# A change to a kernel

A Trainium2 kernel in raw Bass. Each change is traced through the code before it is run; then its result is given, and at the end why.

## The inputs

From the reference program:

~~~python
D_MODEL = 1024
BATCH = 1
SEQ = 256
DEPTH = 2
GRID_W = 64
CTX_LEN = 256
D_CONV = 512
CONV_K = 31
D_SSD = 512
SSD_HEADDIM = 64
SSD_HEADS = D_SSD // SSD_HEADDIM
SSD_GROUPS = 2
SSD_STATE = 128
SSD_CONV_K = 5
SSD_CHUNK = 128
D_BC = SSD_GROUPS * SSD_STATE
D_XBC = D_SSD + 2 * D_BC
D_MIX = D_CONV + D_SSD
D_IN = 2 * D_CONV + D_SSD + D_XBC + 2 * SSD_HEADS
MOE_GROUPS = 4
MOE_PER_GROUP = 4
N_EXPERTS = MOE_GROUPS * MOE_PER_GROUP
MOE_TOPK = 2
EXPERT_FF = 256
RMS_EPS = 1e-6
LN_EPS = 1e-5
DEPTH_2 = 4
CHUNK = 64
N_MIXERS = 3
EPS = 1e-6
N_FOX = (DEPTH_2 + 2) // 3
N_S5 = (DEPTH_2 + 1) // 3
N_POOL = DEPTH_2 // 3
FOX_HEADS = 16
FOX_HEAD_DIM = D_MODEL // FOX_HEADS
Q_BLOCK = 128
FOX_IN = 3 * D_MODEL + FOX_HEADS
FORGET_BIAS_CENTER = 3.0
S5_GROUP = 16
S5_GROUPS = D_MODEL // S5_GROUP
S5_STATE = 64
S5_DT_MIN = 1e-3
S5_DT_MAX = 1e-1
POOL_WINDOWS = (2, 4, 8, 16)
POOL_GROUPS = len(POOL_WINDOWS)
POOL_WIDTH = D_MODEL // POOL_GROUPS
F32 = jnp.float32
def setup_inputs(seed=0):
    out = dict(first_inputs(seed))
    for name, value in second_inputs(seed + 1).items():
        if name != "x":
            out[name + "_2"] = value
    return out
def setup_inputs(seed=0):
    import zlib
    import numpy as np
    out = dict(_drawn_inputs(seed))
    spreads = {}
    factors = {'g_mix': 3.019,
     'conv_ln_g': 5.606,
     'conv_ln_b': 5.427,
     'ssd_conv_b': 7.797,
     'd_skip': 64.0,
     'ssd_norm_g': 8.363,
     'b_router_group': 39.857,
     'b_router_expert': 27.828,
     's5_a_re_2': 64.0,
     's5_b_re_2': 2.92,
     's5_b_im_2': 2.849,
     's5_c_re_2': 2.9,
     's5_c_im_2': 2.858,
     'pool_b_2': 8.0,
     'g_ffn': 4.906,
     'conv_b': 2.727}
    for name, (base, spread) in spreads.items():
        noise = np.random.default_rng([zlib.crc32(name.encode()), seed]).standard_normal(out[name].shape)
        drawn = base * np.exp(spread * noise) if base else spread * noise
        out[name] = jnp.asarray(drawn.astype(out[name].dtype))
    for name, factor in factors.items():
        out[name] = (out[name] * factor).astype(out[name].dtype)
    return out
~~~

## The kernel

This version passes the check below. Parts that the changes do not touch are left out, as marked.

~~~python
import math
from contextlib import ExitStack
import numpy as np
import concourse.bass as bass
import concourse.mybir as mybir
ALU = mybir.AluOpType
ACT = mybir.ActivationFunctionType
AX = mybir.AxisListType
F32 = mybir.dt.float32
BF16 = mybir.dt.bfloat16
F32R = mybir.dt.float32r
I32 = mybir.dt.int32
# ... lines 13 to 23 left out
HEADS = 8
# ... lines 25 to 138 left out
def program(nc, dram, out, known):
# ... lines 140 to 151 left out
    def at(name, key=None):
        return sem(name), known.get((name, key), 1)
# ... lines 154 to 161 left out
    with ctx:
# ... lines 163 to 178 left out
        wide = sb("wide", [4160])
# ... lines 180 to 511 left out
        def _(pe):
# ... lines 513 to 581 left out
                for j, ch in enumerate(W_IN_ORDER):
                    tok = slice(0, 2 * T) if l == 0 or 12 <= ch < 18 else slice(0, T)
                    groups.append((lambda bank, tok=tok: bank[:, tok], by_column(SB3, HT_r, tok, j % 2)))
                groups.append((lambda bank: bank[:], by_column(SB3, HT_r, slice(0, 2 * T), 0)))
                project(("win", l), groups, [0, 1, 2, 3, 4, 5], lambda c: at("normed", (("mix", l), c)),
                        lambda j: at(*win_taken(l, j)))
                narrow_turned(("win", l), 16, 6, 0, 2 * TB).then_inc(*done("dt_raw", l))
            def ssd(l, s, full):
                o = s * T
                da = dts[:, 5, :, :]
                b0, b1 = 2 * s, 2 * s + 1
                for c in range(KC):
                    pe.wait_ge(*at("ssd_in", (l, c)))
                for b in range(TB):
                    for c in range(4):
                        i = nc.tensor.transpose(ps[6 + b][:, c * P:c * P + P],
                                                HT[:, c, o + b * P:o + b * P + P], ident)
                    i.then_inc(*done("x_tok", (l, s, b)))
                pe.wait_ge(*at("x_tok_sb", (l, s, 0)))
                for b in range(TB):
                    for g in range(2):
                        i = nc.tensor.transpose(ps[6][:, (2 * b + g) * P:(2 * b + g + 1) * P],
                                                HT[:, 4 + g, o + b * P:o + b * P + P], ident)
                i.then_inc(*done("b_tok", (l, s)))
                pe.wait_ge(*at("da", l))
                pe.wait_ge(*at("x_tok_sb", (l, s, 1)))
                ac = ps[7]
                mm(ac[:, 0:8], up, da[:, b0, 0:8], start=True, stop=True)
                mm(ac[:, 16:24], one, da[:, b0, 0:8], start=True, stop=False)
                mm(ac[:, 16:24], up, da[:, b1, 0:8], start=False, stop=True)
                mm(ac[:, 24:32], lo, da[:, b1, 8:16], start=True, stop=True)
                mm(ac[:, 8:16], lo, da[:, b0, 8:16], start=True, stop=False)
                mm(ac[:, 8:16], one, da[:, b1, 8:16], start=False, stop=True)
                mm(ac[:, 32:48], one, da[:, b0, :], start=True, stop=False)
                mm(ac[:, 32:48], one, da[:, b1, :], start=False, stop=True).then_inc(*done("acum", (l, s)))
                if full:
                    for g in range(2):
                        pe.wait_ge(*(at("b_tok_sb", (l, s)) if g == 0 else at("acum_sb", (l, s))))
                        for b in range(TB):
                            i = mm(ps[6 + g][:, b * T:b * T + T], HT[:, 4 + g, o + b * P:o + b * P + P],
                                   HT[:, 6 + g, o:o + T], start=True, stop=True)
                        i.then_inc(*done("scores", (l, s, g)))
                if s == 1:
                    pe.wait_ge(*at("xw", l))
                    pe.wait_ge(*at("b_tok_sb", (l, s)))
                    for g in range(2):
                        if full:
                            pe.wait_ge(*at("scores_sb", (l, s, g)))
                        for b in range(TB):
                            i = mm(ps[6 + g][:], btok[:, b, g, :], xw[:, b, :, g * T:g * T + T],
                                   start=b == 0, stop=b == TB - 1)
                        i.then_inc(*done("states", (l, g)))
                if not full:
                    return
                def decay(h):
                    f, b = ps[2 * (h % 2)], ps[2 * (h % 2) + 1]
                    if h >= 2:
                        pe.wait_ge(*at("decayed", (l, s, h - 2)))
                    for n in range(2):
                        mm(f[:], r(dar[:, n, b0, h:h + 1]).to_broadcast([P, P]), r(fw), start=n == 0, stop=True, skip_group_check=True)
                        mm(f[:, 2 * P:], r(dar[:, n, b1, h:h + 1]).to_broadcast([P, P]), r(fw[:, 0:2 * P]), start=False, stop=True, skip_group_check=True)
                    fm = f[:].rearrange("p (a m c) -> p a m c", a=2, m=2)[:, :, 1, :]
                    mm(fm, identb, mask_f.unsqueeze(1).to_broadcast([P, 2, P]), start=False, stop=True, skip_group_check=True)
                    for n in range(2):
                        mm(b[:], r(dar[:, n, b1, 8 + h:9 + h]).to_broadcast([P, P]), r(bw), start=n == 0, stop=True, skip_group_check=True)
                        mm(b[:, 0:2 * P], r(dar[:, n, b0, 8 + h:9 + h]).to_broadcast([P, P]), r(bw[:, 2 * P:]), start=False, stop=True, skip_group_check=True)
                    bm = b[:].rearrange("p (a m c) -> p a m c", a=2, m=2)[:, :, 0, :]
                    mm(bm, identb, mask_b.unsqueeze(1).to_broadcast([P, 2, P]), start=False, stop=True, skip_group_check=True)\
                        .then_inc(*done("decay", (l, s, h)))
                def outputs(h):
                    c, q = h // 2, (h % 2) * HD
                    if h % 2 == 0 and c >= 2:
                        pe.wait_ge(*at("y_taken", (l, s, c - 2)))
                    pe.wait_ge(*at("mix_sb", (l, s, h)))
                    y = ps[4 + c % 2][q:q + HD, 0:T]
                    mm(y, xtok[:, 0, h * HD:h * HD + HD], mix0[:, h % 2, :], start=True, stop=False)
                    i = mm(y, xtok[:, 1, h * HD:h * HD + HD], mix1[:, h % 2, :], start=False, stop=s == 1)
                    if s == 0:
                        g, w = h // 4, (h % 4) * HD
                        mm(y, h0[:, g, 0, w:w + HD], off_f[:, h % 2, :], start=False, stop=False)
# ... lines 662 to 670 stand in the diff
                    pe.wait_ge(*ready(c))
                    i = mm(ps[bank][:, 0:tok.stop - tok.start], k("mean512"), src(c), start=c == 0, stop=c == 3)
                i.then_inc(*done("mean4", name))
            def wout(l, tok):
                groups = [(lambda bank: bank[:, 0:tok.stop], by_column(HT_r, MIX_r, tok, j % 2)) for j in range(KC)]
                project(("wout", l), groups, [0, 1, 2, 3], lambda c: at("mixed", (l, c)),
                        lambda j: at("res_dve", (("wout", l), j)))
            def router(l, blocks):
                narrow(("rt", l), MIX_r, HT_r, slice(0, blocks * P), lambda c: at("normed", (("ffn", l), c)))
            def tokens(l, blocks):
                for b in range(blocks):
                    if b >= 2:
                        pe.wait_ge(*at("h_tok", (l, b - 2)))
                    t = slice(b * P, b * P + P)
                    for c in range(KC):
                        o = ps[2 * (b % 2) + c // 4][:, (c % 4) * P:(c % 4) * P + P]
                        mm(o, MIX_r[:, c, t], ident, start=True, stop=False)
                        i = mm(o, HT_r[:, c, t], ident, start=False, stop=True)
                    i.then_inc(*done("h_turned", (l, b)))
                    if b == 0:
                        narrow_turned(("rt", l), ROUTES, 6, 0, blocks).then_inc(*done("logits", l))
                pe.wait_ge(*at("picks", l))
                for b in range(blocks):
                    o = ps[6][:, 128 + EXPERTS * b:128 + EXPERTS * b + EXPERTS]
                    for b2 in range(b + 1):
                        mm(o, up if b2 == b else one, picked[:, b2, :], start=b2 == 0, stop=b2 == b)
                for b in range(blocks):
                    i = mm(ps[6][:, 256:256 + EXPERTS], one, picked[:, b, :], start=b == 0, stop=b == blocks - 1)
                i.then_inc(*done("ranks", l))
            def experts(name, blocks):
                c0, d0, slices = SPLIT_AT[name], DOWN_AT[name], PER_BLOCK * blocks
                split0, raw0, hid0, taken0 = (base(x, name) for x in ("x_split", "hid_raw", "hidden", "out_taken"))
                loop_base("x_turned", name, blocks)
                loop_base("hid_turned", name, slices)
                def turn_rows(b, g):
                    pe.wait_ge(rows_loaded(name, b), 16 * (b // 2 + 1) + 16 * g)
                    if split0 or b or not isinstance(g, int):
                        pe.wait_ge(sem("x_split"), split0 + b + RING // 2 * g)
                    for c in range(KC):
                        i = nc.tensor.transpose(ps[6 + c // 4][:, (c % 4) * P:(c % 4) * P + P],
                                                xrows[:, b % 2, c * P:c * P + P], ident)
                    i.then_inc(sem("x_turned"), 1)
                def gate_up(j, g, half):
                    b = j // 2
                    wh, wl = low_ready(c0 + j, g)
                    pe.wait_ge(sem("x_split"), split0 + b + 1 + RING // 2 * g)
                    for c in range(half * KC // 2, (half + 1) * KC // 2):
                        a = slice(c * TCOLS, c * TCOLS + TCOLS)
                        i = mm3(ps[4 + j % 2][:, 0:TCOLS], (r(xT[:, b % 2, 0, c, :]), r(xT[:, b % 2, 1, c, :])),
                                (wh[:, a], wl[:, a]), c == 0, c == KC - 1)
                    if half:
                        i.then_inc(sem("tile_free"), 1)
                def turn_hidden(j, g):
                    pe.wait_ge(sem("hid_raw"), raw0 + j + 1 + RING * g)
                    nc.tensor.transpose(ps[4 + j % 2][:, TCOLS:TCOLS + P], hrows[:, j % 2, :], ident).then_inc(sem("hid_turned"), 1)
                def down(j, g):
                    d, b = d0 + j, j // 2
                    if j % 2 == 0 and (taken0 or b >= 2 or not isinstance(g, int)):
                        pe.wait_ge(sem("out_taken"), taken0 + b - 1 + RING // 2 * g)
                    pe.wait_ge(sem("down_low_dve"), d + 1 + RING * g)
                    pe.wait_ge(sem("down_low_pool"), d + 1 + RING * g)
                    pe.wait_ge(sem("hidden"), hid0 + j + 1 + RING * g)
                    dh, dl = r(dhigh[d % HIGH][:]), r(dring_r[d % RING][:])
                    h = (r(hid[:, j % 2, 0, 0:P]), r(hid[:, j % 2, 1, 0:P]))
                    for n in range(2):
                        a = slice(n * D // 2, (n + 1) * D // 2)
                        i = mm3(ps[2 * (b % 2) + n][:], h, (dh[:, a], dl[:, a]), j % 2 == 0, j % 2 == 1)
                    i.then_inc(sem("down_free"), 1)
                def one(j, g):
                    if j % 2 == 0 and j // 2 + 1 < blocks:
                        turn_rows(j // 2 + 1, g)
                    if j + 1 < slices:
                        gate_up(j + 1, g, 0)
                    turn_hidden(j, g)
                    if j + 1 < slices:
                        gate_up(j + 1, g, 1)
                    down(j, g)
                turn_rows(0, 0)
                gate_up(0, 0, 0)
                gate_up(0, 0, 1)
# ... lines 751 to 966 left out
        def _(act):
# ... lines 968 to 1007 left out
                    act.wait_ge(*ready(2 * p + 1))
                    act_fn(sq[:, 2 * p:2 * p + 2, tok], XT[:, 2 * p:2 * p + 2, tok], ACT.Square)\
                        .then_inc(*done("squares", (n, p)))
            def root(n, tok):
                act.wait_ge(*at("mean_square", n))
                act_fn(rms[:, 0:tok.stop], ps[7][:, 0:tok.stop], ACT.Sqrt, bias=k("eps6")).then_inc(*done("root", n))
            def split_high(n, dst, src, bias, streams):
                for c in range(KC):
                    for s in range(streams):
                        act.wait_ge(*at("scaled", (n, c, s)))
                        o, i = r(dst[:, c, s * T:s * T + T]), src[:, c, s * T:s * T + T]
                        i = nc.scalar.copy(o, i) if bias is None else act_fn(o, i, ACT.Identity, bias=bias(c, s))
                        i.then_inc(*done("norm_high", (n, c, s)))
            def narrow(name, bank, n, tokens):
                act.wait_ge(*proj_at(name, LONE[name[0]]))
                nc.scalar.copy(narrow_sb[0:n, 0:tokens], bank[0:n, 0:tokens]).then_inc(*done("narrow_sb", name))
            def win(l):
                streams = 1 if l == DEPTH - 1 else 2
                for j, ch in enumerate(W_IN_ORDER):
                    if ch >= 4:
                        act.wait_ge(*proj_at(("win", l), j))
                    if ch < 4:
                        pass
                    elif ch < 8:
                        if ch >= 6:
                            act.wait_ge(*at("gated", (l, ch - 6)))
                        act_fn(sig[:, ch % 2, 0:streams * T], ps[j % 6][:, 0:streams * T], ACT.Sigmoid)\
                            .then_inc(*done("win_act", (l, j)))
                    elif ch < 12:
                        act_fn(zs[:, ch - 8, 0:streams * T], ps[j % 6][:, 0:streams * T], ACT.Silu)\
                            .then_inc(*done("win_act", (l, j)))
                    else:
                        if ch == 12:
                            act.wait_ge(*at("wide_zero", l))
                        n = 2 if ch < 18 else streams
                        act_fn(xbc[:, ch - 12, 0:n, 2:2 + T],
                               ps[j % 6][:, 0:n * T].rearrange("p (a b) -> p a b", a=n), ACT.Copy)\
                            .then_inc(*done("win_act", (l, j)))
                    if j % 2 and j // 2 + 2 < WIN_TILES:
                        make_high(SPLIT_AT["win", l] + j // 2 + 2)
                narrow(("win", l), ps[len(W_IN_ORDER) % 6], 16, 2 * T)
            def softplus_log(name, key, e, src):
                act.wait_ge(*at(name + "_abs", key))
                act_fn(e, src, ACT.Exp, scale=-1.0)
                act.drain()
                act_fn(e, e, ACT.Ln, bias=1.0).then_inc(*done(name + "_log", key))
            def ssd_in(l):
                streams = 1 if l == DEPTH - 1 else 2
                for c in range(8):
                    act.wait_ge(*at("sconv", l))
                    n = 2 * T if c < 6 else streams * T
                    act_fn(HT[:, c, 0:n], HT[:, c, 0:n], ACT.Silu).then_inc(*done("ssd_in", (l, c)))
            def ssd(l, s, full):
                for b in range(TB):
                    act.wait_ge(*at("x_tok", (l, s, b)))
                    nc.scalar.copy(xtok[:, b, :], ps[6 + b][:]).then_inc(*done("x_tok_sb", (l, s, b)))
                act.wait_ge(*at("b_tok", (l, s)))
                nc.scalar.copy(btok[:].rearrange("p a b c -> p (a b c)"), ps[6][:]).then_inc(*done("b_tok_sb", (l, s)))
                if full:
                    for g in range(2):
                        act.wait_ge(*at("scores", (l, s, g)))
                        nc.scalar.copy(score[:, g, :, :].rearrange("p a b -> p (a b)"), ps[6 + g][:])\
                            .then_inc(*done("scores_sb", (l, s, g)))
                if s == 1:
                    act.wait_ge(*at("to_end", l))
                    act_fn(wst[:, 1, :, :], wst[:, 0, :, :], ACT.Exp).then_inc(*done("end_decay", l))
                    for g in range(2):
                        act.wait_ge(*at("states", (l, g)))
                        nc.scalar.copy(h0[:, g, :, :].rearrange("p a b -> p (a b)"), ps[6 + g][:]).then_inc(*done("h0", (l, g)))
                if not full:
                    return
                act.wait_ge(*at("acum_sb", (l, s)))
                for h in range(HEADS):
                    p = h % 2
                    f, b = ps[2 * p], ps[2 * p + 1]
                    act.wait_ge(*at("decay", (l, s, h)))
                    if h >= 2:
                        act.wait_ge(*at("mix_sb", (l, s, h - 2)))
                    act_fn(dec_f0[:, p, :], f[:, P:3 * P], ACT.Exp, bias=nacum[:, 0, h:h + 1])
                    act_fn(dec_f1[:, p, :], f[:, 3 * P:], ACT.Exp, bias=nacum[:, 1, h:h + 1])
# ... lines 1088 to 1093 stand in the diff
                                   b[:].rearrange("p (a m c) -> p a m c", a=2, m=2)[:, :, 1, :], ACT.Exp)
                    i.then_inc(*done("decayed", (l, s, h)))
            def mixer_norms(l, tok):
                act.wait_ge(*at("centred", l))
                act_fn(sq[:, 0:4, tok], MIX[:, 0:4, tok], ACT.Square).then_inc(*done("ln_sq", l))
                act.wait_ge(*at("y_done", l))
                act_fn(sq[:, 4:8, tok], MIX[:, 4:8, tok], ACT.Square).then_inc(*done("ssd_sq", l))
                act.wait_ge(*at("mean4", ("ln_var", l)))
                act_fn(rms[:, tok], ps[7][:, tok], ACT.Sqrt, bias=k("eps5")).then_inc(*done("ln_root", l))
                act.wait_ge(*at("mean4", ("ssd_ms", l)))
                act.wait_ge(*at("ln_rstd", l))
                act_fn(rms[:, tok], ps[6][:, tok], ACT.Sqrt, bias=k("eps6")).then_inc(*done("ssd_root", l))
                for c in range(4):
                    act.wait_ge(*at("ln_scaled", l))
                    act_fn(MIX[:, c, tok], MIX[:, c, tok], ACT.Silu, bias=v(f"ln_b{l}")[:, c:c + 1],
                           scale=v(f"ln_g{l}")[:, c:c + 1])
                act.drain()
                for c in range(KC):
                    if c >= 4:
                        act.wait_ge(*at("ssd_out", (l, c - 4)))
                    nc.scalar.copy(r(HT_r[:, c, tok]), MIX[:, c, tok]).then_inc(*done("mix_high", (l, c)))
            def router(l, blocks):
                narrow(("rt", l), ps[5], ROUTES, blocks * P)
                make_high(SPLIT_AT["rt", l] + 2)
                act.wait_ge(*at("rt_shift", l))
                act_fn(rt[:, 2, :, 0:4], rt[:, 1, :, 0:4], ACT.Exp)
                act_fn(rt[:, 2, :, 4:8], rt[:, 1, :, 4:8], ACT.Exp).then_inc(*done("rt_exp", l))
            def experts(name, blocks, row0):
                t0, c0, d0, slices = TILE_AT[name], SPLIT_AT[name], DOWN_AT[name], PER_BLOCK * blocks
                turned0, hid_turned0 = base("x_turned", name), base("hid_turned", name)
                taken0 = loop_base("out_taken", name, blocks)
                stored0 = [loop_base(f"y_stored{p}", name, 16 * blocks // 2) for p in range(2)]
                loop_base("gate_act", name, slices)
                loop_base("x_high", name, blocks)
                loop_base("hid_high", name, slices)
                def split_rows(b, g):
                    act.wait_ge(sem("x_turned"), turned0 + b + 1 + RING // 2 * g)
                    for n in range(2):
                        i = nc.scalar.copy(r(xT[:, b % 2, 0, 4 * n:4 * n + 4, :].rearrange("p a b -> p (a b)")), ps[6 + n][:])
                    i.then_inc(sem("x_high"), 1)
                def store(b, g):
                    act.wait_ge(sem("down_free"), d0 + 2 * b + 2 + RING * g)
                    if stored0[b % 2] or b >= 2 or not isinstance(g, int):
                        act.wait_ge(sem(f"y_stored{b % 2}"), stored0[b % 2] + 16 * (b // 2) + 16 * g)
                    for n in range(2):
                        i = nc.scalar.copy(yrows[:, b % 2, n * D // 2:(n + 1) * D // 2], ps[2 * (b % 2) + n][:])
                    i.then_inc(sem("out_taken"), 1)
                    act.wait_ge(sem("out_taken"), taken0 + b + 1 + RING // 2 * g)
                    dst = y_slots[row0 + P * b:row0 + P * b + P] if isinstance(g, int) else \
                        y_slots[bass.ds(row0 + P * b + 2 * P * g, P)]
                    act.dma_start(dst, yrows[:, b % 2, :]).then_inc(sem(f"y_stored{b % 2}"), 16)
                def one(j, g):
                    act.wait_ge(sem("tile_free"), t0 + j + 1 + RING * g)
                    act_fn(gact[:, j % 2, 0:P], ps[4 + j % 2][:, 0:P], ACT.Silu).then_inc(sem("gate_act"), 1)
                    if j + 2 < slices:
                        make_high(c0 + j + 2, g)
                    act.wait_ge(sem("hid_turned"), hid_turned0 + j + 1 + RING * g)
                    nc.scalar.copy(r(hid[:, j % 2, 0, 0:P]), ps[4 + j % 2][:, TCOLS:TCOLS + P]).then_inc(sem("hid_high"), 1)
                    if j % 2 == 0 and j // 2 + 1 < blocks:
                        split_rows(j // 2 + 1, g)
                    if j + 1 < slices:
                        make_down_high(d0 + j + 1, g)
                    if j % 2:
                        store(j // 2, g)
                if name[0] == "over":
                    for a in range(2):
                        make_high(c0 + a)
                make_down_high(d0)
                split_rows(0, 0)
                slices_loop(act, slices, one, 0 if taken0 else 1)
            def moe(l, blocks):
                for b in range(blocks):
                    act.wait_ge(*at("h_turned", (l, b)))
                    for n in range(2):
                        i = nc.scalar.copy(htok[:, b, n * D // 2:(n + 1) * D // 2], ps[2 * (b % 2) + n][:])
                    i.then_inc(*done("h_tok", (l, b)))
                experts(("moe", l), EXPERTS, 0)
                name = ("over", l)
                def skip():
                    act.drain()
# ... lines 1174 to 1307 left out
        def _(dve):
# ... lines 1309 to 1441 left out
            def ssd(l, s, full):
# ... lines 1443 to 1445 left out
                if s == 1:
# ... lines 1447 to 1456 left out
                    for b in range(TB):
                        for d in range(2):
                            i = tt(xw[:, b, d, :].rearrange("p (h c) -> p h c", h=HEADS),
                                   xtok[:, b, :].rearrange("p (h c) -> p h c", h=HEADS),
                                   wst[:, 0, b, 8 * d:8 * d + 8].unsqueeze(2).to_broadcast([P, HEADS, HD]), ALU.mult)
# ... lines 1462 to 1476 left out
                for h in range(HEADS):
# ... lines 1478 to 2024 left out
~~~

## The check

Each version is built for the chip and then run in the instruction-level simulator with its race detector on. The run must end, and the outputs must be finite and agree with the reference within bounds. A version can fail by a data race, a semaphore race, a deadlock, NaN or inf, wrong values, a read of memory that it has not written, or a refusal by the build. The simulator fills memory that was never written with NaN and refuses most reads of bytes that still belong to an earlier tile.

## Change 1, to the kernel above

~~~diff
--- before.py
+++ after.py
@@ -662,9 +662,10 @@
                         i = mm(y, h0[:, g, 1, w:w + HD], off_b[:, h % 2, :], start=False, stop=True)
                     i.then_inc(*done("y", (l, s, h)))
                 decay(0)
+                decay(1)
                 for h in range(HEADS):
-                    if h + 1 < HEADS:
-                        decay(h + 1)
+                    if h + 2 < HEADS:
+                        decay(h + 2)
                     outputs(h)
             def mean4(name, src, bank, tok, ready):
                 for c in range(4):
@@ -1088,6 +1089,8 @@
                     act_fn(dec_b1[:, p, :], b[:, P:3 * P], ACT.Exp, bias=nacum[:, 1, 8 + h:9 + h])
                     i = act_fn(dec_b0[:, p, :], b[:, 0:P], ACT.Exp, bias=nacum[:, 0, 8 + h:9 + h])
                     if s == 0:
+                        if h >= 2:
+                            act.wait_ge(*at("y", (l, s, h - 2)))
                         act_fn(off_f[:, p, :].rearrange("p (a c) -> p a c", a=2),
                                f[:].rearrange("p (a m c) -> p a m c", a=2, m=2)[:, :, 0, :], ACT.Exp)
                         i = act_fn(off_b[:, p, :].rearrange("p (a c) -> p a c", a=2),
~~~

### Trace

1. The hunks.
- Hunk 1 (TensorE `ssd`): `decay(1)` joins the prologue and the loop issues `decay(h + 2)` ahead of `outputs(h)`. It touches banks 0 to 3, banks 4 and 5, and the semaphores `decay`, `decayed`, `mix_sb`, `y`, `y_taken`.
- Hunk 2 (ScalarE `ssd`): for `s == 0` and `h >= 2`, a wait on `y(l, s, h - 2)` precedes the writes of `off_f[:, p]` and `off_b[:, p]`.

2. TensorE order, with HEADS = 8.
- Old: d0, d1, o0, d2, o1, d3, o2, ..., d7, o6, o7.
- New: d0, d1, d2, o0, d3, o1, d4, o2, d5, o3, d6, o4, d7, o5, o6, o7.
- Each decay runs once, in ascending order, and so does each output. The increments of `decay` and `y` keep their order and count, so the values that `at` gives are unchanged. The pair d0, d1 already stood back to back, so the prologue meets banks 0 to 3 as before.

3. Banks 0 to 3. Can d(h+2) overwrite `ps[2 * (h % 2)]` and the next bank while ScalarE still reads head h? It opens with `pe.wait_ge(*at("decayed", (l, s, h - 2)))`. So d2 waits for decayed(0), d5 for decayed(3), d7 for decayed(5). That increment rides on the last ScalarE reader of the pair. ScalarE reads the banks only after `act.wait_ge(*at("decay", (l, s, h)))`. Both directions hold for the printed readers.

4. Deadlock: does the new wait close a cycle?
- d2 needs decayed(0), which needs decay(0) and `acum_sb`. Neither stands behind d2.
- o0 needs mix_sb(0) from VectorE.
- ScalarE h = 2 needs decay(2), mix_sb(0) and y(0). TensorE reaches o0 straight after d2, with nothing owed by ScalarE h = 2.
- d3 needs decayed(1), which needs no `y`.
- d4 needs decayed(2), which needs y(0). o0 is issued before d4.
- d7 needs decayed(5), which needs y(3). o3 precedes d6.
- ScalarE h = 7 needs y(5), issued right after d7.

In general decayed(h) needs y(h-2), and o(h-2) stands before d(h+1) and d(h+2). The printed lines form no cycle.

5. VectorE's part in a cycle. The body of its head loop is left out. TensorE needs `y_taken(c - 2)` at o4 and o6: y_taken(0), which can rest on y(0) and y(1), and y_taken(1), which can rest on y(2) and y(3). Each o(h) now sits behind a wait on decayed(h). In the old order, o(h) was issued before d(h+2) and d(h+2) waited on decayed(h). ScalarE's wait on `mix_sb(h - 2)` ahead of rewriting `dec_f0[:, p]` marks the producer of `mix_sb` as the reader of the `dec_*` buffers. So mix_sb(h) follows decayed(h)'s writes, and o(h) gains no dependency of a new kind. ScalarE h now needs y(h-2), hence mix_sb(h-2), which it already waited on directly. For h = 6 it also needs y_taken(0), through o4.

6. `off_f` and `off_b`: who protected the rewrite of slot p? o(h-2) reads `off_f[:, h % 2, :]` and `off_b[:, h % 2, :]` when `s == 0`. In the old order d(h) came after o(h-2), so decay(h) covered those reads. The Trainium skill, in "TensorE: Matmul & The Clock Gate", states that matmuls start and end in program order. Now d(h) comes before o(h-2), so that cover is gone. Hunk 2 replaces it. `i.then_inc(*done("y", (l, s, h)))` sits on the `off_b` matmul, the last one of o(h), and ScalarE waits for it before both writes. For h = 2 the wait is on y(0), and for h = 7 on y(5); both share the slot's parity. Heads 0 and 1 write at the same points as before. With `s == 1` the buffers are neither written nor read.

7. Read after write on `off_*`. Previously o(h) relied on mix_sb(h). Now d(h+2) waits on decayed(h) directly ahead of o(h) for h = 0 to 5. o6 and o7 keep their old cover through `mix_sb`: decayed(6) and decayed(7) were not waited on by TensorE before either.

8. Other users of the lost ordering. `mix0[:, h % 2]` and `mix1[:, h % 2]` are read by o(h-2) and rewritten for head h. Could their writer have relied on the chain y(h-2), decay(h), decayed(h)?
- For `s == 0`, decayed(h) still follows y(h-2) through the new wait, provided the writer waits on `decayed`.
- For `s == 1` with `full`, ScalarE has no such wait. decayed(2) needs only decay(2) and mix_sb(0), and both can be met while o0 still reads slot 0 of `mix0` and `mix1`.
- `win` uses `streams = 1 if l == DEPTH - 1 else 2`, so layer 0 carries two streams, and a full pass at `s == 1` is provided for by `stop=s == 1` in `outputs`.
- Whether VectorE waits on y(h-2) before writing `mix0` and `mix1` stands in the left-out lines 1478 onward.

9. Banks 4 and 5. The order of the outputs and their `y_taken` waits is untouched. The decay groups use other banks, so the written-bits of an open `y` group are not cleared. Each group still opens with `start=True`.

10. Weighing. The printed lines show no deadlock, no new operand and no extra space. The riskiest printed access is ScalarE's rewrite of `off_f[:, p]` and `off_b[:, p]`, closed by `act.wait_ge(*at("y", (l, s, h - 2)))`. One exposure stays open: the rewrite of `mix0` and `mix1` at `s == 1`, which would be a data race if VectorE holds no wait on `y`. On the printed lines the forecast is a pass, with that race as the main alternative.

Verdict before the run: it passes the check (chance of passing: 66 in 100).

### Result

The version passed the check.

## Why change 1 passed

A near version failed with a data race:

~~~text
RaceCondition: Single-core race (core 0)
READ(wide) without proper synchronization with prior op WRITE(wide) which is Activation instruction #168, but this READ is only synchronized with Activation instructions through #157.
Prior Instruction I-13590 : ACT Activation out=[dt.float32@wide_set+1536:[[4160, 128], [1, 256]]] in=[dt.float32@bank0_set:[[512, 128], [256, 2], [1, 128]], 0, 1, 0] func=ActivationFunctionType.Exp 
[cut]
~~~

From that version to this one:

~~~diff
--- before.py
+++ after.py
@@ -1090,4 +1090,6 @@
                     i = act_fn(dec_b0[:, p, :], b[:, 0:P], ACT.Exp, bias=nacum[:, 0, 8 + h:9 + h])
                     if s == 0:
+                        if h >= 2:
+                            act.wait_ge(*at("y", (l, s, h - 2)))
                         act_fn(off_f[:, p, :].rearrange("p (a c) -> p a c", a=2),
                                f[:].rearrange("p (a m c) -> p a m c", a=2, m=2)[:, :, 0, :], ACT.Exp)
~~~

The change issues `decay(h + 2)` ahead of `outputs(h)`, so the TensorE order becomes d0, d1, d2, o0, d3, o1. The weak place is the two-slot pair `off_f[:, p, :]`, `off_b[:, p, :]`, written by ScalarE and read by the `h0` matmuls of `outputs` when `s == 0`.

The rule comes from the code: a slot is rewritten only after a wait that covers its last reader. Before the change `decay(h)` stood behind `outputs(h - 2)`, so ScalarE's wait on `decay` gave that cover; the Trainium skill, "TensorE: Matmul & The Clock Gate", states that matmuls end in program order. Now `decay(2)` precedes `outputs(0)`, and `act.wait_ge(*at("y", (l, s, h - 2)))` supplies the cover, since `y` rides on the last matmul of `outputs`.

The near version lacks only that wait. Its message names a read of `wide` unordered with I-13590, Activation instruction #168: an Exp from `bank0` with pattern `[256, 2], [1, 128]` into 256 elements, the form of the `off_f` write for an even head. The reader is cut, but the numbers fit one reader. ScalarE issues six Exps per head at `s == 0`, so #157, eleven before #168, is the `off_b` write that carries `decayed` for head h - 2, the wait that `decay(h)` takes just ahead of `outputs(h - 2)`. That places the read at the matmul on `off_f[:, h % 2, :]` in `outputs(h - 2)`, which could then read head h's values. The pass shows the simulator's run only; no chip run is shown.

The trace in hindsight. The forecast was right. Step 6 decided it: it named the lost cover of `off_f` and `off_b` and the `y` wait that replaces it, the line whose absence races in the near version.

Step 5 is false in one claim: "Each o(h) now sits behind a wait on decayed(h)". That holds for h = 0 to 5 only, as step 7 says. The last decay, d7, waits on decayed(5), so o6 and o7 have no such TensorE wait ahead of them.

Steps 5, 7 and 8 rested on the left-out VectorE head loop, step 5 by inference about `mix_sb`. The result settles step 8's doubt for this run: the detector reported no race on `mix0` and `mix1` at `s == 1`, and no deadlock arose through `y_taken`. The line that protects those buffers is not printed.

To carry over. When a producer is issued one trip earlier on an engine's queue, list every two-slot buffer whose rewrite was covered only by a wait on that producer's semaphore, and check that each now has a wait on the completion of its last reader.
